# A change to a kernel

A Trainium2 kernel in Tile. Each change is traced through the code before it is run; then its result is given, and at the end why.

## The inputs

From the reference program:

~~~python
D_MODEL = 1024
BATCH = 1
SEQ = 512
DEPTH = 2
CHUNK = 64
N_A_LAYERS = DEPTH // 2
N_B_LAYERS = DEPTH - N_A_LAYERS
A_HEADS = 4
A_DV = D_MODEL // A_HEADS
A_DQK = A_DV // 2
A_QK_W = A_HEADS * A_DQK
A_V_W = A_HEADS * A_DV
A_PROJ = 2 * A_QK_W + 2 * A_V_W + 2 * A_HEADS
B_HEADS = 16
B_DH = D_MODEL // B_HEADS
B_KV_PROJ = 2 * D_MODEL + B_HEADS
Q_BLOCK = 128
D_FF = 4 * D_MODEL
EPS = 1e-6
kernel_name = "yoco_mlstm_fox_adaln_encoder"
_drawn_inputs = setup_inputs
def setup_inputs(seed: int = 0) -> dict:
    key = jax.random.key(seed)
    ks = jax.random.split(key, 17)
    f32 = jnp.float32
    nrm = lambda k, shape: jax.random.normal(k, shape, f32)
    d = D_MODEL
    return {
        "x": nrm(ks[0], (BATCH, SEQ, d)),
        "c": nrm(ks[1], (BATCH, d)),
        "ada_w": nrm(ks[2], (DEPTH, d, 6 * d)) * (0.5 * d ** -0.5),
        "ada_b": nrm(ks[3], (DEPTH, 6 * d)) * 0.02,
        "a_w_in": nrm(ks[4], (N_A_LAYERS, d, A_PROJ)) * d ** -0.5,
        "a_b_i": nrm(ks[5], (N_A_LAYERS, A_HEADS)) * 0.1,
        "a_b_f": jnp.linspace(3.0, 6.0, A_HEADS, dtype=f32)[None, :] + 0.1 * nrm(ks[6], (N_A_LAYERS, A_HEADS)),
        "a_head_gain": 1.0 + 0.02 * nrm(ks[7], (N_A_LAYERS, A_HEADS, A_DV)),
        "a_w_out": nrm(ks[8], (N_A_LAYERS, A_V_W, d)) * A_V_W ** -0.5,
        "kv_gain": 1.0 + 0.02 * nrm(ks[9], (d,)),
        "b_w_kv": nrm(ks[10], (d, B_KV_PROJ)) * d ** -0.5,
        "b_fg_bias": jnp.linspace(1.0, 5.0, B_HEADS, dtype=f32) + 0.1 * nrm(ks[11], (B_HEADS,)),
        "b_w_q": nrm(ks[12], (N_B_LAYERS, d, d)) * d ** -0.5,
        "b_w_out": nrm(ks[13], (N_B_LAYERS, d, d)) * d ** -0.5,
        "mlp_w1": nrm(ks[14], (DEPTH, d, D_FF)) * d ** -0.5,
        "mlp_w2": nrm(ks[15], (DEPTH, D_FF, d)) * D_FF ** -0.5,
        "final_gain": 1.0 + 0.02 * nrm(ks[16], (d,)),
    }
def setup_inputs(seed=0):
    import zlib
    import numpy as np
    out = dict(_drawn_inputs(seed))
    spreads = {}
    factors = {'a_b_i': 8.0, 'a_head_gain': 8.0, 'kv_gain': 8.0, 'final_gain': 2.857}
    for name, (base, spread) in spreads.items():
        noise = np.random.default_rng([zlib.crc32(name.encode()), seed]).standard_normal(out[name].shape)
        drawn = base * np.exp(spread * noise) if base else spread * noise
        out[name] = __import__('jax').numpy.asarray(drawn.astype(out[name].dtype))
    for name, factor in factors.items():
        out[name] = (out[name] * factor).astype(out[name].dtype)
    return out
~~~

## The kernel

This version passes the check below.

~~~python
from contextlib import ExitStack
import concourse.bass as bass
import concourse.tile as tile
from concourse import mybir
from concourse._compat import with_exitstack
from concourse.masks import make_identity
F32 = mybir.dt.float32
F32R = mybir.dt.float32r
BF16 = mybir.dt.bfloat16
AF = mybir.ActivationFunctionType
ALU = mybir.AluOpType
AX = mybir.AxisListType
P = 128
D = 1024
S = 512
NJ = D // P
NT = S // P
EPS = 1e-6
HA, DQK, DV = 4, 128, 256
HB, DH = 16, 64
QSCALE = DQK ** -0.5
KSCALE = DH ** -0.5
NEG = -1.0e30
GSLOT = 2 * (DV + 2)
FILL = [(2, 2, 2, 2)] * 6 + [(0, 1, 1, 1), (1, 1, 1, 0)]
MID = 5
RATES = (1.0, 1.0, 1.0, 2.8, 1.05)
C_ADAB, C_HG, C_KV, C_FG, C_C, C_GA, C_GB = 0, 96, 104, 112, 120, 128, 129
N_COLS = 130
SH1, SC1, G1, SH2, SC2, G2 = range(6)
FULL = slice(0, S)
HALF = [slice(0, 256), slice(256, 512)]
@with_exitstack
def tile_encoder(ctx: ExitStack, tc, x, cols, sel, adaw0, adaw, win, wga, woa, wkv, wgb, wq, wob, w1, w2, out):
    nc = tc.nc
    mm = nc.tensor.matmul
    act = nc.scalar.activation
    dve = nc.vector
    stt = nc.vector.scalar_tensor_tensor
    const = ctx.enter_context(tc.tile_pool(name="const", bufs=1))
    xp = ctx.enter_context(tc.tile_pool(name="xp", bufs=NJ))
    wrp = ctx.enter_context(tc.tile_pool(name="wrp", bufs=3))
    wlp = ctx.enter_context(tc.tile_pool(name="wlp", bufs=5))
    whp = ctx.enter_context(tc.tile_pool(name="whp", bufs=5))
    gp = ctx.enter_context(tc.tile_pool(name="gp", bufs=40))
    sm = ctx.enter_context(tc.tile_pool(name="sm", bufs=16))
    gw = ctx.enter_context(tc.tile_pool(name="gw", bufs=2))
    pp = ctx.enter_context(tc.tile_pool(name="pp", bufs=1, space=bass.MemoryType.PSUM))
    cnt = [0]
    def nm(s):
        cnt[0] += 1
        return f"{s}_{cnt[0]}"
    def slot(dt=F32, n=S, name="g", tag="g"):
        if tag == "g":
            return gp.tile([P, GSLOT], dt, name=nm(name), tag="g")[:, :n]
        return gp.tile([P, S], dt, name=nm(name), tag=tag, bufs=8)[:, :n]
    def temp(name="t"):
        return gp.tile([P, 256], F32, name=nm(name), tag="t", bufs=8)
    def small(n, name="s"):
        return sm.tile([P, 16], F32, name=nm(name), tag="s")[:, :n]
    turn = [0]
    def bank(name, tag):
        return pp.tile([P, S], F32, name=nm(name), tag=tag, bufs={"A": 4, "B": 3, "C": 1}[tag])
    def flip():
        turn[0] ^= 1
        return ("AAAA", "BBBC")[turn[0]]
    nc.scalar.preload_act_table_set("natural_log_exp_and_others")
    col = const.tile([P, N_COLS], F32, name="col")
    nc.sync.dma_start(col, cols)
    xt = [xp.tile([P, S], F32, name=f"x{j}", tag="x") for j in range(NJ)]
    def colv(i, n=1, p0=0, p1=P):
        return col[p0:p1, i:i + n]
    cond = const.tile([P, NJ], F32, name="cond")
    act(cond, colv(C_C, NJ), AF.Exp, scale=-1.0)
    dve.tensor_scalar(cond, cond, 1.0, None, ALU.add)
    dve.reciprocal(cond, cond)
    dve.tensor_tensor(cond, cond, colv(C_C, NJ), op=ALU.mult)
    condb = slot(n=32 * NJ, name="condb").rearrange("p (j o) -> p j o", o=32)
    dve.tensor_copy(condb, cond.rearrange("p (j o) -> p j o", o=1).broadcast_to([P, NJ, 32]))
    ident = const.tile([P, P], F32, name="ident")
    make_identity(nc, ident)
    identb = const.tile([P, P], BF16, name="identb")
    dve.tensor_copy(identb, ident)
    ones_d = const.tile([P, P], F32, name="ones_d")
    nc.gpsimd.memset(ones_d, 1.0 / D)
    ones32 = const.tile([P, 32], F32, name="ones32")
    nc.gpsimd.memset(ones32, 1.0)
    maskb = const.tile([P, P], BF16, name="maskb")
    nc.gpsimd.memset(maskb, 0.0)
    nc.gpsimd.affine_select(maskb, maskb, pattern=[[-1, P]], compare_op=ALU.is_ge, fill=NEG, base=0, channel_multiplier=1)
    eps = const.tile([P, 1], F32, name="eps")
    nc.gpsimd.memset(eps, EPS)
    one = const.tile([P, 1], F32, name="one")
    nc.gpsimd.memset(one, 1.0)
    mod = [const.tile([P, 48], F32, name=f"mod{l}") for l in range(2)]
    omsc = [const.tile([P, 16], F32, name=f"omsc{l}") for l in range(2)]
    def modc(l, v, j):
        return mod[l][:, 8 * v + j:8 * v + j + 1]
    def raw_unit(ap):
        r = wrp.tile([P, 2, S], F32, name=nm("raw"), tag="raw")
        nc.sync.dma_start(r.rearrange("p a b -> p (a b)"), ap)
        return r
    def split(dst_hi, dst_lo, src):
        nc.scalar.copy(dst_hi, src)
        dve.tensor_tensor(dst_lo, src, dst_hi.bitcast(F32), op=ALU.subtract)
    def unit(ap, quiet=False):
        r = raw_unit(ap)
        lo = wlp.tile([P, 2, S], F32R, name=nm("wlo"), tag="wlo")
        hi = whp.tile([P, 2, S], F32R, name=nm("whi"), tag="whi")
        split(hi, lo, r)
        if not quiet:
            tick()
        return hi, lo
    def ada_rows(ps, n=P):
        rows = slot(name="adarow")[0:n]
        nc.scalar.copy(rows, ps[0:n])
        return rows
    def ada_cols(rows, n=P):
        tp = bank("adaT", "C")
        for b in range(4):
            nc.tensor.transpose(tp[:, b * n:(b + 1) * n], rows[:, b * P:(b + 1) * P], ident[0:n, 0:n])
        return tp
    def ada_first(q):
        ps = bank("ada", "C")
        for kp in range(4):
            for kk in range(2):
                k = 2 * kp + kk
                c = 32 * (k % 4)
                u = slot(name="u", tag=("kt", "qt")[q % 2])
                nc.sync.dma_start(u, adaw0[q, kp, :, kk * S:kk * S + S])
                mm(ps[c:c + 32, :], condb[:, k, :], u, start=k < 4, stop=k >= 4)
        tp = ada_cols(ada_rows(ps))
        t = small(4, "adat")
        dve.tensor_reduce(t, tp.rearrange("p (b c) -> p b c", c=P)[:, :, 0:P:32], axis=AX.X, op=ALU.add)
        j = 2 * q
        dve.tensor_tensor(mod[0][:, j:j + 2], t[:, 0:2], colv(C_ADAB + j, 2), op=ALU.add)
        stt(omsc[0][:, j:j + 2], t[:, 2:4], 1.0, colv(C_ADAB + 8 + j, 2), op0=ALU.add, op1=ALU.add)
    fill = []
    def ada_dve(l, vs):
        acc, st = {}, {}
        ng = 2 * len(vs)
        n = 32 * ng
        def step(g, kp):
            if kp == 0:
                acc[g] = gp.tile([P, S], F32, name=nm("adaacc"), tag="acc", bufs=4)
            q = 2 * (6 * l + vs[0] - 2) + g
            for kk in range(2):
                k = 2 * kp + kk
                u = wrp.tile([P, S], F32, name=nm("araw"), tag="araw", bufs=2)
                nc.sync.dma_start(u, adaw[q // 4, q % 4, kp, :, kk * S:kk * S + S])
                if k == 0:
                    dve.tensor_scalar(acc[g], u, cond[:, k:k + 1], None, ALU.mult)
                else:
                    stt(acc[g], u, cond[:, k:k + 1], acc[g], op0=ALU.mult, op1=ALU.add)
        def rows():
            ps = bank("ada", "C")
            last = mm(ps[n - 32:n, :], ones32, acc[ng - 1], start=True, stop=True)
            with tc.issue_after(last.ins):
                for g in range(ng - 1):
                    mm(ps[32 * g:32 * g + 32, :], ones32, acc[g], start=True, stop=True)
            st["rows"] = ada_rows(ps, n)
        def finish():
            tp = ada_cols(st["rows"], n)
            o = 8 * vs[0]
            dve.tensor_tensor(
                mod[l][:, o:o + 4 * ng].rearrange("p (c b) -> p c b", b=4),
                tp[:, 0:4 * n].rearrange("p (b q) -> p q b", q=n)[:, 0:n:32, :],
                colv(C_ADAB + 48 * l + o, 4 * ng).rearrange("p (c b) -> p c b", b=4), op=ALU.add)
            for v in vs:
                if v in (SC1, SC2):
                    o = 8 * (v // 3)
                    dve.tensor_scalar(omsc[l][:, o:o + 8], mod[l][:, 8 * v:8 * v + 8], 1.0, None, ALU.add)
        for g in range(ng):
            for kp in range(4):
                fill.append((l, vs[0], lambda g=g, kp=kp: step(g, kp), False))
        fill.append((l, vs[0], rows, True))
        fill.append((l, vs[0], finish, True))
    rate = [0.0, 0.0]
    held = [""]
    def tick():
        rate[1] += rate[0]
        while rate[1] >= 1.0 and fill and not (fill[0][3] and "C" in held[0]):
            rate[1] -= 1.0
            fill.pop(0)[2]()
    def need(l, v):
        while fill and fill[0][:2] <= (l, v):
            fill.pop(0)[2]()
    def squares(js, sl, acc=None, add=None):
        new = temp if sl.stop - sl.start <= 256 else slot
        for j in js:
            sq = new(name="sq")
            act(sq, xt[j][:, sl], AF.Square)
            if acc is None:
                acc = sq
            else:
                (add or dve).tensor_tensor(acc, acc, sq, op=ALU.add)
        return acc
    def rstd(sl, accs, r=None):
        n = sl.stop - sl.start
        ps = bank("ms", "C")
        for i, acc in enumerate(accs):
            mm(ps[:, :n], ones_d, acc, start=i == 0, stop=i == len(accs) - 1)
        r = r if r is not None else (temp if n <= 256 else slot)(name="rstd")
        act(r, ps[:, :n], AF.Ln, bias=eps)
        act(r, r, AF.Exp, scale=-0.5)
        return r
    low = {}
    def squares_low():
        low["acc"] = squares(range(4), FULL, add=nc.gpsimd)
    def rstd_half(i, r=None, last=8):
        accs = [squares(range(4, last), HALF[i], low["acc"][:, HALF[i]])]
        if last < 8:
            accs.append(squares(range(last, 8), HALF[i]))
        return rstd(HALF[i], accs, r)
    def modulated(l, vsh, osc, r, sl, hi, lo, js=range(NJ)):
        n = sl.stop - sl.start
        new = temp if n <= 256 else slot
        for j in js:
            w = new(name="w")
            stt(w, xt[j][:, sl], omsc[l][:, osc + j:osc + j + 1], r, op0=ALU.mult, op1=ALU.mult)
            sh = modc(l, vsh, j)
            act(hi[j][:, sl], w, AF.Identity, bias=sh)
            stt(lo[j][:, sl], w, sh, hi[j][:, sl].bitcast(F32), op0=ALU.add, op1=ALU.subtract)
    def prod3(us, ps, k, m, sl, rhi, rlo):
        wh, wl = us[k // 2]
        kk = k % 2
        c = slice(m * P, (m + 1) * P)
        mm(ps[:, sl], wh[:, kk, c], rlo[k][:, sl], start=k == 0, stop=False)
        mm(ps[:, sl], wl[:, kk, c], rhi[k][:, sl], start=False, stop=False)
        mm(ps[:, sl], wh[:, kk, c], rhi[k][:, sl], start=False, stop=k == NJ - 1)
    def gemm_a(aps, rhi, rlo, evac, halves=False, tag=None, between=None, us=None, mid=None, pre=None):
        us = us or (pre["us"] if pre else [])
        def step(ps, k, m, sl):
            prod3(us, ps, k, m, sl, rhi, rlo)
        sl = HALF[0] if halves else FULL
        tg = tag or flip()
        if mid:
            tg = tg.replace("C", "A")
        held[0] = tg
        ps = [pre["ps"] if pre and m == 0 else bank("ga", tg[m]) for m in range(4)]
        for k in range(NJ):
            if mid and k == MID:
                mid()
            if len(us) <= k // 2:
                us.append(unit(aps[k // 2], mid is not None))
            for m in range(4):
                if not (pre and m == 0 and k < pre["k"]):
                    step(ps[m], k, m, sl)
        for m in range(4):
            evac(m, ps[m], sl)
        if between:
            between()
        if halves:
            sl = HALF[1]
            tg = tag or flip()
            if mid:
                tg = {"BBBC": "BBBA", "AAAA": "AAAB"}[tg]
            if between:
                for m in range(4):
                    p = bank("ga", tg[m])
                    for k in range(NJ):
                        step(p, k, m, sl)
                    evac(m, p, sl)
            else:
                ps = [bank("ga", tg[m]) for m in range(4)]
                for k in range(NJ):
                    for m in range(4):
                        step(ps[m], k, m, sl)
                for m in range(4):
                    evac(m, ps[m], sl)
    def gemm_b(aps, lhi, llo, evac, halves=False, tag=None, mid=None):
        tg = tag or flip()
        if mid:
            tg = tg.replace("C", "A")
        held[0] = tg
        us = []
        for ts in ((0, 1), (2, 3)) if halves else (range(NT),):
            ps = {t: bank("gb", tg[t]) for t in ts}
            for k in range(NJ):
                if mid and k == MID and ts[0] == 0:
                    mid()
                if len(us) <= k // 2:
                    us.append(unit(aps[k // 2]))
                wh, wl = us[k // 2]
                kk = k % 2
                for t in ts:
                    c = slice(t * P, (t + 1) * P)
                    mm(ps[t], lhi[k][:, c], wl[:, kk], start=k == 0, stop=False)
                    mm(ps[t], llo[k][:, c], wh[:, kk], start=False, stop=False)
                    mm(ps[t], lhi[k][:, c], wh[:, kk], start=False, stop=k == NJ - 1)
            for t in ts:
                evac(t, ps[t])
    def gate_weights(wg, groups):
        G = whp.tile([P, NJ, P], F32R, name=nm("G"), tag="whi")
        nc.gpsimd.memset(G.bitcast(F32), 0.0)
        n = wg.shape[2]
        gr = gw.tile([P, NJ, 16], F32, name=nm("gr"), tag="gr")[:, :, :n]
        nc.sync.dma_start(gr, wg)
        for (c0, c1, o) in groups:
            nc.scalar.copy(G[:, :, o:o + c1 - c0], gr[:, :, c0:c1])
            dve.tensor_tensor(G[:, :, 64 + o:64 + o + c1 - c0], gr[:, :, c0:c1],
                              G[:, :, o:o + c1 - c0].bitcast(F32), op=ALU.subtract)
        return G
    def gates(G, rhi, rlo):
        ps = bank("gate", "B")
        for k in range(NJ):
            mm(ps, G[:, k], rlo[k], start=k == 0, stop=False)
            mm(ps, G[:, k], rhi[k], start=False, stop=k == NJ - 1)
        lo = slot(name="glo")
        nc.scalar.copy(lo[0:64], ps[64:128])
        return ps, lo
    def neg_logf_cumsum(z, n):
        a = slot(name="az")[0:n]
        act(a, z, AF.Abs)
        act(a, a, AF.Exp, scale=-1.0)
        act(a, a, AF.Ln, bias=one[0:n])
        b = slot(name="bz")[0:n]
        act(b, z, AF.Relu, scale=-1.0)
        dve.tensor_tensor(a, a, b, op=ALU.add)
        G = slot(name="G")[0:n]
        on = slot(name="on")[0:n]
        dve.memset(on, 1.0)
        dve.tensor_tensor_scan(G, on, a, 0.0, op0=ALU.mult, op1=ALU.add)
        return G, on
    def out_proj(l, w, yh, yl, between, pre=None):
        for gi in range(2):
            def ev(m, ps, sl, gi=gi):
                j = 4 * gi + m
                stt(xt[j][:, sl], ps[:, sl], modc(l, G1, j), xt[j][:, sl], op0=ALU.mult, op1=ALU.add)
            gemm_a([w[gi, i] for i in range(4)], yh, yl, ev, halves=gi == 1, between=between if gi == 1 else None,
                   pre=None if gi else pre)
            if gi == 0:
                squares_low()
    def mlstm(l, hhi, hlo, G0, uq, between):
        qh, ql, kh, kl = [], [], [], []
        def ev_q(m, ps, sl):
            qh.append(slot(F32R, name="qh", tag="qt"))
            ql.append(slot(F32R, name="ql", tag="qt"))
            act(qh[m], ps, AF.Copy, scale=QSCALE)
            stt(ql[m], ps, QSCALE, qh[m].bitcast(F32), op0=ALU.mult, op1=ALU.subtract)
        def ev_k(m, ps, sl):
            kh.append(slot(F32R, name="kh", tag="kt"))
            kl.append(slot(F32R, name="kl", tag="kt"))
            split(kh[m], kl[m], ps)
        gemm_a([win[0, i] for i in range(4)], hhi, hlo, ev_q, tag="AAAA", us=uq)
        psg, glo = gates(G0, hhi, hlo)
        zz = slot(name="zz")
        stt(zz[0:64], psg[0:64], colv(C_GA, 1, 0, 64), glo[0:64], op0=ALU.add, op1=ALU.add)
        G, on = neg_logf_cumsum(zz[32:36], 4)
        pk = slot(name="pk")
        dve.memset(pk[0:64], 0.0)
        g = pk[0:4]
        dve.tensor_tensor(g, zz[0:4], G, op=ALU.add)
        M = slot(name="M")[0:4]
        dve.tensor_tensor_scan(M, on[0:4], g, 0.0, op0=ALU.mult, op1=ALU.max)
        e = slot(name="e")[0:4]
        dve.tensor_tensor(e, G, M, op=ALU.subtract)
        act(pk[32:36], e, AF.Exp)
        mr = slot(F32R, name="mr")
        dve.memset(mr[0:64].bitcast(F32), 0.0)
        nc.scalar.copy(mr[0:4], M)
        dve.tensor_tensor(mr[32:36], M, mr[0:4].bitcast(F32), op=ALU.subtract)
        tp = bank("gT", "C")
        for t in range(NT):
            nc.tensor.transpose(tp[:, t * 64:(t + 1) * 64], pk[0:64, t * P:(t + 1) * P], ident[0:64, 0:64])
        gc = const.tile([P, NT, 64], F32, name="gc")
        nc.scalar.copy(gc.rearrange("p t c -> p (t c)"), tp[:, :NT * 64])
        gemm_a([win[1, i] for i in range(4)], hhi, hlo, ev_k, tag="AAAA")
        rate[0] = RATES[1]
        vh, vl, sig = {}, {}, {}
        def ev_v(c):
            def f(t, ps):
                a = slot(F32R, GSLOT, name="vh").rearrange("p (h d) -> p h d", h=2)
                b = slot(F32R, GSLOT, name="vl").rearrange("p (h d) -> p h d", h=2)
                vh[t, c], vl[t, c] = a, b
                split(a[:, :, :DV], b[:, :, :DV], ps.rearrange("p (h d) -> p h d", h=2))
                for dst, val in ((a, 1.0), (b, 0.0)):
                    nc.gpsimd.affine_select(dst[:, :, DV:DV + 2], a[:, :, 0:2].bitcast(F32), pattern=[[0, 2], [0, 2]],
                                            compare_op=ALU.is_gt, fill=val, base=-1, channel_multiplier=0)
            return f
        def ev_o(c):
            def f(t, ps):
                a, s = slot(name="oa"), slot(name="os")
                act(a, ps, AF.Abs)
                dve.tensor_scalar(s, ps, 0.0, None, ALU.min)
                act(a, a, AF.Exp, scale=-1.0)
                act(a, a, AF.Ln, bias=one)
                dve.tensor_tensor(s, s, a, op=ALU.subtract)
                act(s, s, AF.Exp)
                sig[t, c] = s
            return f
        A = {}
        def scores(h):
            mb = bank("mb", "C")
            mm(mb, selr[:, h], mr[0:64], start=True, stop=True)
            for grp in ((0,), (1,), (2, 3)):
                ps = bank("sT", "B")
                W = slot(name="W")
                o = 0
                offs = []
                for j in grp:
                    n = S - j * P
                    ks = slice(j * P, (j + 1) * P)
                    q = slice(j * P, S)
                    mm(ps[:, o:o + n], kh[h][:, ks], ql[h][:, q], start=True, stop=False)
                    mm(ps[:, o:o + n], kl[h][:, ks], qh[h][:, q], start=False, stop=False)
                    mm(ps[:, o:o + n], kh[h][:, ks], qh[h][:, q], start=False, stop=True)
                    act(W[:, o:o + n], mb[:, q], AF.Exp, bias=gc[:, j, h:h + 1], scale=-1.0)
                    nc.gpsimd.affine_select(W[:, o:o + P], W[:, o:o + P], pattern=[[1, P]],
                                            compare_op=ALU.is_ge, fill=0.0, base=0, channel_multiplier=-1)
                    offs.append((j, o))
                    o += n
                dve.tensor_tensor(W[:, :o], ps[:, :o], W[:, :o], op=ALU.mult)
                ah, al = slot(F32R, name="ah"), slot(F32R, name="al")
                split(ah[:, :o], al[:, :o], W[:, :o])
                for j, oo in offs:
                    A[h, j] = (ah, al, oo)
        def mix(h):
            c, hh = h // 2, h % 2
            Dn = small(NT, "Dn")
            sq = small(NT, "ss")
            for i in range(NT):
                ps = bank("num", "B")
                n = DV + 2
                for j in range(i + 1):
                    ah, al, o = A[h, j]
                    b = slice(o + (i - j) * P, o + (i - j + 1) * P)
                    mm(ps[:, :n], ah[:, b], vl[j, c][:, hh], start=j == 0, stop=False)
                    mm(ps[:, :n], al[:, b], vh[j, c][:, hh], start=False, stop=False)
                    mm(ps[:, :n], ah[:, b], vh[j, c][:, hh], start=False, stop=j == i)
                d = slice(hh * DV, (hh + 1) * DV)
                junk = temp(name="junk")
                act(junk, ps[:, :DV], AF.Square, accum_out=sq[:, i:i + 1])
                act(Dn[:, i:i + 1], ps[:, DV:DV + 1], AF.Abs)
                dve.tensor_tensor(sig[i, c][:, d], ps[:, :DV], sig[i, c][:, d], op=ALU.mult)
            dve.tensor_tensor(Dn, Dn, gc[:, :, 32 + h], op=ALU.max)
            dve.reciprocal(Dn, Dn)
            dve.tensor_tensor(sq, sq, Dn, op=ALU.mult)
            dve.tensor_tensor(sq, sq, Dn, op=ALU.mult)
            act(sq, sq, AF.Ln, scale=1.0 / DV, bias=eps)
            act(sq, sq, AF.Exp, scale=-0.5)
            dve.tensor_tensor(sq, sq, Dn, op=ALU.mult)
            for i in range(NT):
                d = slice(hh * DV, (hh + 1) * DV)
                dve.tensor_scalar(sig[i, c][:, d], sig[i, c][:, d], sq[:, i:i + 1], None, ALU.mult)
        yh, yl = [None] * NJ, [None] * NJ
        def ytrans(h):
            for f in range(2 * h, 2 * h + 2):
                ps = bank("yT", "C")
                b = slice((f % 4) * P, (f % 4 + 1) * P)
                for i in range(NT):
                    nc.tensor.transpose(ps[:, i * P:(i + 1) * P], sig[i, h // 2][:, b], ident)
                gn = colv(C_HG + f)
                yh[f], yl[f] = slot(F32R, name="yh", tag="kt"), slot(F32R, name="yl", tag="qt")
                act(yh[f], ps, AF.Copy, scale=gn)
                stt(yl[f], ps, gn, yh[f].bitcast(F32), op0=ALU.mult, op1=ALU.subtract)
        def vg(c):
            gemm_b([win[2 + c, i] for i in range(4)], hhi, hlo, ev_v(c), tag="AAAA", halves=c == 1)
        def og(c):
            gemm_b([win[4 + c, i] for i in range(4)], hhi, hlo, ev_o(c), tag="AAAA")
        vg(0)
        scores(0)
        scores(1)
        og(0)
        mix(0)
        scores(2)
        mix(1)
        scores(3)
        og(1)
        ytrans(0)
        ytrans(1)
        vg(1)
        mix(2)
        mix(3)
        ytrans(2)
        ytrans(3)
        need(l, G1)
        rate[0] = RATES[2]
        out_proj(l, woa, yh, yl, between)
    def fox(l, khi, klo, rs, mid, between):
        V = {}
        def ev_v(c):
            def f(t, ps):
                V[t, c] = slot(name="V")
                nc.scalar.copy(V[t, c], ps)
            return f
        gemm_b([wkv[2, i] for i in range(4)], khi, klo, ev_v(0), halves=True, mid=mid)
        gemm_b([wkv[3, i] for i in range(4)], khi, klo, ev_v(1))
        psg, glo = gates(gate_weights(wgb, [(0, 16, 0)]), khi, klo)
        zz = slot(name="zz")
        stt(zz[0:16], psg[0:16], colv(C_GB, 1, 0, 16), glo[0:16], op0=ALU.add, op1=ALU.add)
        G, _ = neg_logf_cumsum(zz[0:16], 16)
        Gh, Gl = slot(F32R, name="Gh"), slot(F32R, name="Gl")
        split(Gh[0:16], Gl[0:16], G)
        oh, ol = [None] * NJ, [None] * NJ
        KF, K1, Q1 = {}, {}, {}
        def ev_k(c):
            def f(m, ps, sl):
                KF[4 * c + m] = slot(name="kf")
                nc.scalar.copy(KF[4 * c + m], ps)
            return f
        hhi, hlo = pairs("h")
        for sl, r in zip(HALF, rs):
            modulated(l, SH1, 0, r, sl, hhi, hlo)
        for c in range(2):
            gemm_a([wkv[c, i] for i in range(4)], khi, klo, ev_k(c))
        def halves(a):
            return slice(64 * a, 64 * a + 64), slice(64 - 64 * a, 128 - 64 * a)
        K2 = [[slot(F32R, name="k2", tag="kt") for _ in range(2)] for _ in range(2)]
        Q2 = [[slot(F32R, name="q2", tag="qt") for _ in range(2)] for _ in range(2)]
        for b in range(2):
            for a in range(2):
                oth = halves(a)[1]
                dve.memset(K2[b][a][oth].bitcast(F32), 0.0)
                dve.memset(Q2[b][a][oth].bitcast(F32), 1.0)
        def kprep(pr, a):
            own, oth = halves(a)
            h = 2 * pr + a
            k1, k2 = slot(F32R, name="k1", tag="kt"), K2[pr % 2][a]
            nc.scalar.copy(k1[own], KF[pr][own])
            nc.sync.dma_start(k1[oth].bitcast(F32), k1[own].bitcast(F32))
            nc.gpsimd.tensor_tensor(k2[own], KF[pr][own], k1[own].bitcast(F32), op=ALU.subtract)
            o = oth.start
            nc.sync.dma_start(k2[o:o + 1].bitcast(F32), Gh[h:h + 1].bitcast(F32))
            nc.sync.dma_start(k2[o + 1:o + 2].bitcast(F32), Gl[h:h + 1].bitcast(F32))
            K1[h] = k1
        def qproj(pr):
            st = {}
            def prod(k):
                if k == 0:
                    st["w"] = [w.rearrange("p a b -> p (a b)").rearrange("p (k m) -> p k m", m=P) for w in unit(wq[pr])]
                    st["ps"] = bank("q", "B" if pr == 1 else "C")
                wh, wl = st["w"]
                ps = st["ps"]
                mm(ps, wh[:, k], hlo[k], start=k == 0, stop=False)
                mm(ps, wl[:, k], hhi[k], start=False, stop=False)
                mm(ps, wh[:, k], hhi[k], start=False, stop=k == NJ - 1)
                if k == NJ - 1:
                    qh, ql = slot(F32R, name="qh"), slot(F32R, name="ql")
                    act(qh, ps, AF.Copy, scale=KSCALE)
                    stt(ql, ps, KSCALE, qh.bitcast(F32), op0=ALU.mult, op1=ALU.subtract)
                    for a in range(2):
                        own, oth = halves(a)
                        q1, q2 = slot(F32R, name="q1", tag="qt"), Q2[pr % 2][a]
                        for dst, src in ((q1[own], qh), (q1[oth], ql), (q2[own], qh)):
                            nc.sync.dma_start(dst.bitcast(F32), src[own].bitcast(F32))
                        Q1[2 * pr + a] = q1
            return [lambda k=k: prod(k) for k in range(NJ)]
        pre = {"us": []}
        def outp(k):
            if k == 0:
                pre["ps"] = bank("ga", "C")
            if k % 2 == 0:
                pre["us"].append(unit(wob[0, k // 2]))
            prod3(pre["us"], pre["ps"], k, 0, FULL, oh, ol)
            pre["k"] = k + 1
        LG, PT, OT = {}, {}, {}
        def logits(pr, i):
            n = (i + 1) * P
            ts = slice(i * P, n)
            for a in range(2):
                h = 2 * pr + a
                ps = bank("lg", "A")
                mm(ps[:, :n], Q1[h][:, ts], K1[h][:, :n], start=True, stop=False)
                mm(ps[:, :n], Q2[pr % 2][a][:, ts], K2[pr % 2][a][:, :n], start=False, stop=False)
                mm(ps[:, ts], identb, maskb, start=False, stop=True)
                LG[a, i] = ps
        def softmax(pr, i):
            n = (i + 1) * P
            out = []
            for a in range(2):
                mx, dn = small(1, "mx"), small(1, "dn")
                ps = LG[a, i]
                dve.tensor_reduce(mx, ps[:, :n], axis=AX.X, op=ALU.max, negate=True)
                p = temp(name="p")[:, :n] if n <= 256 else slot(name="p", n=n)
                act(p, ps[:, :n], AF.Exp, bias=mx, accum_out=dn)
                dve.reciprocal(dn, dn)
                dve.tensor_scalar(p, p, dn, None, ALU.mult)
                out.append(p)
            return out
        def transposed(pr, i, p):
            n = (i + 1) * P
            for a in range(2):
                tp = bank("pT", "B")
                for j in range(i + 1):
                    nc.tensor.transpose(tp[:, j * P:(j + 1) * P], p[a][:, j * P:(j + 1) * P], ident)
                t = temp(name="pt") if n <= 256 else slot(name="pt")
                if a:
                    nc.scalar.copy(t[:, :n], tp[:, :n])
                else:
                    dve.tensor_copy(t[:, :n], tp[:, :n])
                PT[pr, i, a] = t
        def weighted(pr, i):
            if i == 0:
                OT[pr] = bank("oT", "B")
            oT = OT[pr]
            ts = slice(i * P, (i + 1) * P)
            for j in range(i + 1):
                for a in range(2):
                    h = 2 * pr + a
                    c = (h % 8) * DH
                    mm(oT[64 * a:64 * a + 64, ts], V[j, h // 8][:, c:c + DH], PT[pr, i, a][:, j * P:(j + 1) * P],
                       start=j == 0, stop=j == i)
            if i == NT - 1:
                oh[pr], ol[pr] = slot(F32R, name="oh"), slot(F32R, name="ol")
                split(oh[pr], ol[pr], oT)
        for pr in range(2):
            for a in range(2):
                kprep(pr, a)
        queue = [f for pr in range(NJ) for f in qproj(pr)]
        for _ in range(NJ):
            queue.pop(0)()
        steps = [(pr, i) for pr in range(NJ) for i in range(NT)]
        logits(*steps[0])
        logits(*steps[1])
        for _ in range(NJ):
            queue.pop(0)()
        queue += [lambda k=k: outp(k) for k in range(6)]
        ready = softmax(*steps[0])
        for n, (pr, i) in enumerate(steps):
            p = ready
            if n + 2 < len(steps):
                logits(*steps[n + 2])
            if n + 1 < len(steps):
                ready = softmax(*steps[n + 1])
            transposed(pr, i, p)
            if n:
                weighted(*steps[n - 1])
            for _ in range(FILL[pr][i]):
                queue.pop(0)()
            if i >= 2 and pr + 2 < NJ:
                kprep(pr + 2, i - 2)
        weighted(*steps[-1])
        out_proj(l, wob, oh, ol, between, pre)
    def mlp(l, hhi, hlo, mid, between):
        for c in range(4):
            uh, ul = [], []
            def ev1(m, ps, sl):
                r = temp(name="r") if sl.stop - sl.start <= 256 else slot(name="r")
                act(r, ps[:, sl], AF.Relu)
                dve.tensor_tensor(r, r, r, op=ALU.mult)
                split(cu[m][0][:, sl], cu[m][1][:, sl], r)
            for gi in range(2):
                tg = ("kt", "qt")[gi] if c % 2 == 0 else "g"
                cu = [(slot(F32R, name="uh", tag=tg), slot(F32R, name="ul", tag=tg)) for _ in range(4)]
                uh += [a for a, _ in cu]
                ul += [b for _, b in cu]
                gemm_a([w1[l, 2 * c + gi, i] for i in range(4)], hhi, hlo, ev1, halves=c == 0 and gi == 0, mid=mid if c == 0 and gi == 0 else None)
            need(l, G2)
            rate[0] = RATES[4]
            for gi in range(2):
                def ev2(m, ps, sl, gi=gi):
                    j = 4 * gi + m
                    stt(xt[j][:, sl], ps[:, sl], modc(l, G2, j), xt[j][:, sl], op0=ALU.mult, op1=ALU.add)
                gemm_a([w2[l, c, gi, i] for i in range(4)], uh, ul, ev2, halves=c == 3 and gi == 1, between=between if c == 3 and gi == 1 else None)
                if c == 3 and gi == 0:
                    squares_low()
    def pairs(name):
        return ([slot(F32R, name=name + "h") for _ in range(NJ)], [slot(F32R, name=name + "l") for _ in range(NJ)])
    hhi, hlo = pairs("h")
    uq = []
    for j in range(NJ):
        nc.sync.dma_start(xt[j], x[:, j])
    r0 = rstd(FULL, [squares(range(7), FULL), squares((7,), FULL)])
    for q in range(4):
        ada_first(q)
        if q == 1:
            G0 = gate_weights(wga, [(0, 4, 0), (4, 8, 32)])
        uq.append(unit(win[0, q]))
        modulated(0, SH1, 0, r0, FULL, hhi, hlo, js=(2 * q, 2 * q + 1))
    selr = slot(F32R, name="selr")[0:64].rearrange("p (h m) -> p h m", h=HA)
    seld = slot(name="seld")[0:64]
    nc.sync.dma_start(seld, sel)
    nc.scalar.copy(selr.rearrange("p h m -> p (h m)"), seld)
    for l, vs in ((0, (G1, SH2)), (0, (SC2,)), (0, (G2,)), (1, (SH1, SC1)), (1, (G1, SH2)), (1, (SC2, G2))):
        ada_dve(l, vs)
    rate[0] = RATES[0]
    def norm2(l):
        t = {}
        def half(i):
            if i == 0:
                need(l, SC2)
                t["h"] = pairs("h")
            modulated(l, SH2, 8, rstd_half(i), HALF[i], *t["h"])
        return t, half
    t, half = norm2(0)
    mlstm(0, hhi, hlo, G0, uq, lambda: half(0))
    rate[0] = RATES[3]
    rs = []
    kv = []
    def kvnorm(i):
        if i == 0:
            kv.append([slot(F32R, name="kvh", tag="kt") for _ in range(NJ)])
            kv.append([slot(F32R, name="kvl", tag="qt") for _ in range(NJ)])
        sl = HALF[i]
        r = slot(name="rs", n=256)
        rs.append(rstd_half(i, r))
        for j in range(NJ):
            w = temp(name="w")
            stt(w, xt[j][:, sl], colv(C_KV + j), r, op0=ALU.mult, op1=ALU.mult)
            split(kv[0][j][:, sl], kv[1][j][:, sl], w)
    mlp(0, *t["h"], lambda: half(1), lambda: kvnorm(0))
    need(1, G2)
    t, half2 = norm2(1)
    fox(1, *kv, rs, lambda: kvnorm(1), lambda: half2(0))
    def final(i):
        sl = HALF[i]
        ws = [slot(name="o") for _ in range(4)]
        def gain(js):
            for j in js:
                act(ws[j // 2][:, 256 * (j % 2):256 * (j % 2) + 256], xt[j][:, sl], AF.Copy, scale=colv(C_FG + j))
        gain(range(7))
        rf = rstd_half(i, last=7 if i else 8)
        gain((7,))
        for jp in range(4):
            for e in range(2):
                o = ws[jp][:, 256 * e:256 * e + 256]
                (nc.gpsimd if jp == 3 else dve).tensor_tensor(o, o, rf, op=ALU.mult)
            (nc.sync, nc.scalar)[jp % 2].dma_start(out[:, 2 * jp:2 * jp + 2, sl], ws[jp].rearrange("p (e n) -> p e n", e=2))
    mlp(1, *t["h"], lambda: half2(1), lambda: final(0))
    final(1)
def _units(w):
    import numpy as np
    k, n = w.shape
    a = w.reshape(k // 256, 2, P, n // S, S).transpose(3, 0, 2, 1, 4)
    return np.ascontiguousarray(a).reshape(n // S, k // 256, P, 2 * S)
def _cols(v):
    import numpy as np
    return np.ascontiguousarray(np.asarray(v).reshape(-1, P).T)
def kernel(x, c, ada_w, ada_b, a_w_in, a_b_i, a_b_f, a_head_gain, a_w_out,
           kv_gain, b_w_kv, b_fg_bias, b_w_q, b_w_out, mlp_w1, mlp_w2, final_gain):
    import numpy as np
    import concourse.bacc as _bacc
    import concourse.tile as _tile
    from concourse import mybir as _mybir
    from concourse.bass_utils import run_bass_kernel_spmd as _run
    n = np.asarray
    x, ada_w, ada_b, a_w_in, a_w_out = n(x), n(ada_w), n(ada_b), n(a_w_in), n(a_w_out)
    b_w_kv, b_w_q, b_w_out, mlp_w1, mlp_w2 = n(b_w_kv), n(b_w_q), n(b_w_out), n(mlp_w1), n(mlp_w2)
    f32 = np.float32
    gcols = np.zeros((P, 2), f32)
    gcols[0:4, 0] = n(a_b_i)[0]
    gcols[32:36, 0] = n(a_b_f)[0]
    gcols[0:16, 1] = n(b_fg_bias)
    cols = np.concatenate([_cols(ada_b[0]), _cols(ada_b[1]), _cols(n(a_head_gain)[0].reshape(-1)), _cols(kv_gain),
                           _cols(final_gain), _cols(n(c)[0]), gcols], axis=1)
    sel = np.zeros((64, HA, P), f32)
    for h in range(HA):
        sel[h, h] = 1.0
        sel[32 + h, h] = 1.0
    def gate_w(w):
        return np.ascontiguousarray(w.reshape(NJ, P, -1).transpose(1, 0, 2))
    arrays = {
        "x": np.ascontiguousarray(x[0].T.reshape(NJ, P, S).transpose(1, 0, 2)),
        "cols": np.ascontiguousarray(cols),
        "sel": sel.reshape(64, HA * P),
        "adaw0": _units(ada_w[0][:, :2048].reshape(D, 2, 4, 256).transpose(0, 2, 1, 3).reshape(D, 2048)),
        "adaw": np.concatenate([_units(ada_w[0][:, 2048:]), _units(ada_w[1])]).reshape(5, 4, 4, P, 2 * S),
        "win": _units(a_w_in[0][:, :3072]),
        "wga": gate_w(a_w_in[0][:, 3072:]),
        "woa": _units(a_w_out[0]),
        "wkv": _units(b_w_kv[:, :2048]),
        "wgb": gate_w(b_w_kv[:, 2048:]),
        "wq": np.ascontiguousarray(b_w_q[0].reshape(NJ, P, NJ, P).transpose(2, 1, 0, 3)).reshape(NJ, P, NJ * P),
        "wob": _units(b_w_out[0]),
        "w1": np.stack([_units(mlp_w1[l]) for l in range(2)]),
        "w2": np.stack([np.stack([_units(mlp_w2[l][1024 * i:1024 * (i + 1)]) for i in range(4)]) for l in range(2)]),
    }
    nc = _bacc.Bacc("TRN2", target_bir_lowering=False, num_devices=1)
    args, feed = [], {}
    for name, a in arrays.items():
        feed[f"in_{name}_dram"] = a
        args.append(nc.dram_tensor(f"in_{name}_dram", a.shape, _mybir.dt.from_np(a.dtype), kind="ExternalInput").ap())
    args.append(nc.dram_tensor("out_0_dram", (P, NJ, S), _mybir.dt.float32, kind="ExternalOutput").ap())
    with _tile.TileContext(nc) as tc:
        tile_encoder(tc, *args)
    r = _run(nc, [feed], core_ids=[0])
    got = np.asarray(r.results[0]["out_0_dram"])
    return np.ascontiguousarray(got.transpose(1, 0, 2).reshape(D, S).T).reshape(1, S, D)
~~~

## The check

Each version is built for the chip and then run in the instruction-level simulator with its race detector on. The run must end, and the outputs must be finite and agree with the reference within bounds. A version can fail by a data race, a semaphore race, a deadlock, NaN or inf, wrong values, a read of memory that it has not written, or a refusal by the build. The simulator fills memory that was never written with NaN and refuses most reads of bytes that still belong to an earlier tile. Tile gives a tile its slot at its first write; tiles of one tag take their slots in the order in which the code first writes them, while other ready work may be reordered; a deadlock over slots is found when the kernel is built. The race detector takes semaphore waits and drains, with what follows from them, as order. Queue order serves between TensorE's matmuls and transposes, except in the row-tile case below; on another engine it does not order a compute instruction's write after an earlier compute instruction's read, whatever the distance. It also counts as data races, when nothing orders them, two engines on one PSUM bank and 32-partition quadrant, reads included; two matmuls from different row tiles of one tiling mode into one bank and quadrant; and two Pool instructions in which different Q7 cores both read or both write the same 16 partitions, the cores being counted from each operand's start partition. A wait on an engine's compute instruction covers its earlier compute instructions. Most reads of SBUF or PSUM bytes last written under another tensor's name are refused, padding included.

## Change 1, to the kernel above

~~~diff
--- before.py
+++ after.py
@@ -6,7 +6,6 @@
 from concourse.masks import make_identity
 F32 = mybir.dt.float32
 F32R = mybir.dt.float32r
-BF16 = mybir.dt.bfloat16
 AF = mybir.ActivationFunctionType
 ALU = mybir.AluOpType
 AX = mybir.AxisListType
@@ -20,7 +19,7 @@
 HB, DH = 16, 64
 QSCALE = DQK ** -0.5
 KSCALE = DH ** -0.5
-NEG = -1.0e30
+POS = 1.0e30
 GSLOT = 2 * (DV + 2)
 FILL = [(2, 2, 2, 2)] * 6 + [(0, 1, 1, 1), (1, 1, 1, 0)]
 MID = 5
@@ -42,7 +41,7 @@
     wrp = ctx.enter_context(tc.tile_pool(name="wrp", bufs=3))
     wlp = ctx.enter_context(tc.tile_pool(name="wlp", bufs=5))
     whp = ctx.enter_context(tc.tile_pool(name="whp", bufs=5))
-    gp = ctx.enter_context(tc.tile_pool(name="gp", bufs=40))
+    gp = ctx.enter_context(tc.tile_pool(name="gp", bufs=39))
     sm = ctx.enter_context(tc.tile_pool(name="sm", bufs=16))
     gw = ctx.enter_context(tc.tile_pool(name="gw", bufs=2))
     pp = ctx.enter_context(tc.tile_pool(name="pp", bufs=1, space=bass.MemoryType.PSUM))
@@ -79,15 +78,13 @@
     dve.tensor_copy(condb, cond.rearrange("p (j o) -> p j o", o=1).broadcast_to([P, NJ, 32]))
     ident = const.tile([P, P], F32, name="ident")
     make_identity(nc, ident)
-    identb = const.tile([P, P], BF16, name="identb")
-    dve.tensor_copy(identb, ident)
     ones_d = const.tile([P, P], F32, name="ones_d")
     nc.gpsimd.memset(ones_d, 1.0 / D)
     ones32 = const.tile([P, 32], F32, name="ones32")
     nc.gpsimd.memset(ones32, 1.0)
-    maskb = const.tile([P, P], BF16, name="maskb")
-    nc.gpsimd.memset(maskb, 0.0)
-    nc.gpsimd.affine_select(maskb, maskb, pattern=[[-1, P]], compare_op=ALU.is_ge, fill=NEG, base=0, channel_multiplier=1)
+    mask = const.tile([P, S], F32, name="mask")
+    nc.gpsimd.memset(mask, 0.0)
+    nc.gpsimd.affine_select(mask[:, S - P:], mask[:, S - P:], pattern=[[-1, P]], compare_op=ALU.is_ge, fill=POS, base=0, channel_multiplier=1)
     eps = const.tile([P, 1], F32, name="eps")
     nc.gpsimd.memset(eps, EPS)
     one = const.tile([P, 1], F32, name="one")
@@ -512,7 +509,7 @@
             for a in range(2):
                 oth = halves(a)[1]
                 dve.memset(K2[b][a][oth].bitcast(F32), 0.0)
-                dve.memset(Q2[b][a][oth].bitcast(F32), 1.0)
+                dve.memset(Q2[b][a][oth].bitcast(F32), -1.0)
         def kprep(pr, a):
             own, oth = halves(a)
             h = 2 * pr + a
@@ -537,8 +534,8 @@
                 mm(ps, wh[:, k], hhi[k], start=False, stop=k == NJ - 1)
                 if k == NJ - 1:
                     qh, ql = slot(F32R, name="qh"), slot(F32R, name="ql")
-                    act(qh, ps, AF.Copy, scale=KSCALE)
-                    stt(ql, ps, KSCALE, qh.bitcast(F32), op0=ALU.mult, op1=ALU.subtract)
+                    act(qh, ps, AF.Copy, scale=-KSCALE)
+                    stt(ql, ps, -KSCALE, qh.bitcast(F32), op0=ALU.mult, op1=ALU.subtract)
                     for a in range(2):
                         own, oth = halves(a)
                         q1, q2 = slot(F32R, name="q1", tag="qt"), Q2[pr % 2][a]
@@ -562,44 +559,45 @@
                 h = 2 * pr + a
                 ps = bank("lg", "A")
                 mm(ps[:, :n], Q1[h][:, ts], K1[h][:, :n], start=True, stop=False)
-                mm(ps[:, :n], Q2[pr % 2][a][:, ts], K2[pr % 2][a][:, :n], start=False, stop=False)
-                mm(ps[:, ts], identb, maskb, start=False, stop=True)
+                mm(ps[:, :n], Q2[pr % 2][a][:, ts], K2[pr % 2][a][:, :n], start=False, stop=True)
                 LG[a, i] = ps
         def softmax(pr, i):
             n = (i + 1) * P
             out = []
             for a in range(2):
                 mx, dn = small(1, "mx"), small(1, "dn")
-                ps = LG[a, i]
-                dve.tensor_reduce(mx, ps[:, :n], axis=AX.X, op=ALU.max, negate=True)
                 p = temp(name="p")[:, :n] if n <= 256 else slot(name="p", n=n)
-                act(p, ps[:, :n], AF.Exp, bias=mx, accum_out=dn)
+                dve.tensor_tensor_reduce(p, LG[a, i][:, :n], mask[:, S - n:], 1.0, POS, ALU.add, ALU.min, mx)
+                act(p, p, AF.Exp, bias=mx, scale=-1.0, accum_out=dn)
                 dve.reciprocal(dn, dn)
                 dve.tensor_scalar(p, p, dn, None, ALU.mult)
                 out.append(p)
             return out
         def transposed(pr, i, p):
-            n = (i + 1) * P
+            e = slice(i % 2 * P, i % 2 * P + P)
             for a in range(2):
                 tp = bank("pT", "B")
                 for j in range(i + 1):
                     nc.tensor.transpose(tp[:, j * P:(j + 1) * P], p[a][:, j * P:(j + 1) * P], ident)
-                t = temp(name="pt") if n <= 256 else slot(name="pt")
-                if a:
-                    nc.scalar.copy(t[:, :n], tp[:, :n])
-                else:
-                    dve.tensor_copy(t[:, :n], tp[:, :n])
-                PT[pr, i, a] = t
+                if i % 2 == 0:
+                    PT[pr, a] = [slot(name="pt").rearrange("p (j q) -> p j q", j=2) for _ in range(i // 2 + 1)]
+                for jp, t in enumerate(PT[pr, a]):
+                    js = slice(2 * jp, min(2 * jp + 2, i + 1))
+                    src = tp[:, js.start * P:js.stop * P].rearrange("p (j q) -> p j q", q=P)
+                    if a:
+                        nc.scalar.copy(t[:, 0:js.stop - js.start, e], src)
+                    else:
+                        dve.tensor_copy(t[:, 0:js.stop - js.start, e], src)
         def weighted(pr, i):
-            if i == 0:
+            if i == 1:
                 OT[pr] = bank("oT", "B")
             oT = OT[pr]
-            ts = slice(i * P, (i + 1) * P)
             for j in range(i + 1):
+                q0 = P * max(j - i + 1, 0)
                 for a in range(2):
                     h = 2 * pr + a
                     c = (h % 8) * DH
-                    mm(oT[64 * a:64 * a + 64, ts], V[j, h // 8][:, c:c + DH], PT[pr, i, a][:, j * P:(j + 1) * P],
+                    mm(oT[64 * a:64 * a + 64, (i - 1) * P + q0:(i + 1) * P], V[j, h // 8][:, c:c + DH], PT[pr, a][j // 2][:, j % 2, q0:],
                        start=j == 0, stop=j == i)
             if i == NT - 1:
                 oh[pr], ol[pr] = slot(F32R, name="oh"), slot(F32R, name="ol")
@@ -624,7 +622,7 @@
             if n + 1 < len(steps):
                 ready = softmax(*steps[n + 1])
             transposed(pr, i, p)
-            if n:
+            if n and not i % 2:
                 weighted(*steps[n - 1])
             for _ in range(FILL[pr][i]):
                 queue.pop(0)()
~~~

### Trace

1. The diff, hunk by hunk.
- `BF16` is removed and `NEG` becomes `POS = 1.0e30`.
- `gp` goes from 40 to 39 buffers of tag "g".
- `identb` and `maskb` are removed. `mask` [P, 512] F32 is added: zero, with a triangle in the last 128 columns.
- The Q2 opposite halves are filled with -1.0.
- The Q scale becomes `-KSCALE` in both `qh` and `ql`.
- `logits` loses its mask matmul, and the Q2/K2 matmul gets `stop=True`.
- `softmax` uses `tensor_tensor_reduce` and an in-place Exp with `scale=-1.0`.
- `transposed` writes [P, 2, 256] tiles of tag "g" under the key `PT[pr, a]`.
- `weighted` handles two query blocks at a time, allocates `oT` at i == 1 and is called only at even i, plus once after the loop.

2. Names. Does anything still use `BF16`, `NEG`, `identb` or `maskb`? Apart from the `affine_select` that set up `maskb`, also removed, `identb` and `maskb` were read only in the removed `mm(ps[:, ts], identb, maskb, ...)`, `NEG` only in the old `affine_select`, and `BF16` only in the two removed tiles. Nothing is left dangling.

3. Sign of the logits. Q1 holds -qh in its own half and -ql in the other, and K1 holds kh in both. Q2 own is -qh against k2 own. Q2 opposite is -1.0 against rows Gh, Gl and zeros. The sum is -(q·k + G), so every term is negated once. The new `stop=True` falls on the last matmul of the group, after `start=True` over the same `[:, :n]`. This is consistent.

4. Mask alignment. For i=0, n=128 gives `mask[:, 384:]`, the triangle. For i=1, `mask[:, 256:]` is 128 zero columns and then the triangle. For i=3 it is the whole tile. The `affine_select` keeps 0 where p - m >= 0 and puts 1e30 where the key lies after the query. The memset covers all 512 columns before any read, so no mask byte is unwritten.

5. Softmax arithmetic. `p` = -logit + mask, and `mx` = min over the row starting from POS, which is -max(logit) because the diagonal is always kept. Exp(-p + mx) = exp(logit - max). Masked entries give exp(-1e30) = 0. 1e30 fits in fp32. The in-place Exp waits for the DVE write through Tile, and `accum_out=dn` comes from that Exp. No infinity arises.

6. Operand legality. The DVE instruction reads one PSUM tensor and one SBUF tensor, starts at partition 0 for both and writes SBUF. The Trainium skill's PSUM page allows at most one PSUM tensor input, and there is one. The builder's argument order for `tensor_tensor_reduce` is not printed; out, in0, in1, scale, initial value, op0, op1, accumulator fits the call. The bank of tag A is released once the DVE read finishes, since Exp now reads SBUF.

7. Space. The g pool loses 516*4 = 2064 bytes per partition, padded to 2080, the two bf16 tiles lose 512, and `mask` adds 2048. The total shrinks.

8. Slots of tag "g". At pr=3, i=2 the program-order count is V 8, Gh/Gl 2, h 16, KF 3, oh/ol 6, which is 35. Add p for (3,3), 2, and the new PT tiles, 4: 41 against 39. Does that close a cycle? The fourth PT tile is the blocked one. The transposes of p for (3,3) need only B banks and finished, normalised p tiles. Of the three B banks, one is held by the a=1 transpose output awaiting its copy and one by `oT`. The third serves (3,3) a=0. Its copies go into tiles already allocated, after which it can serve a=1. Both p slots are then free, giving 39. `kprep(5, 1)` can also run early and free a KF slot. So ready work can relieve the pressure. At i=3, `qh`/`ql` can wait on the matmuls of `weighted(3, 3)`, which need no new g slot. A deadlock is not shown by these lines.

9. Layout within a pair. For i=0, `e` = 0:128, one slot, js = 0:1, writing t0[:, 0, 0:128]. For i=1, `e` = 128:256, js = 0:2, writing t0[:, 0:2, 128:256]. For i=3, both tiles get columns 128:256 of both j. In `weighted(pr, 1)`, j=0 has q0=0 and reads t0[:, 0, 0:256], while j=1 has q0=128 and reads t0[:, 1, 128:256]. In `weighted(pr, 3)`, j=2 has q0=0 and reads t1[:, 0, :], and j=3 reads t1[:, 1, 128:]. The gaps t0[:, 1, 0:128] (first pair) and t1[:, 1, 0:128] (second pair) are never read, provided the tiles are those of the right pair.

10. PSUM bits in `oT`. The i=1 group covers columns 0:256 and the i=3 group 256:512, one after the other. The second `start` clears only bits, not finished data. The halves a=0 and a=1 lie in different quadrants. The narrower last matmul adds onto bits set by the wider ones. The sums would be correct.

11. Which tiles does `weighted` find? The key is `(pr, a)` with no i in it, and the list is replaced at every even i: `if i % 2 == 0: PT[pr, a] = [...]`. The loop calls `transposed(pr, i, p)` first and then `if n and not i % 2: weighted(*steps[n - 1])`.
- n=0 (0,0): PT[0,a] = [t0], columns 0:128 of j=0 written. No `weighted`.
- n=1 (0,1): columns 128:256 of j=0 and 1 written. No `weighted`.
- n=2 (0,2): `transposed` binds PT[0,a] = [u0, u1], both new. It writes u0[:, 0:2, 0:128] and u1[:, 0, 0:128]. Then `weighted(0, 1)` looks up PT[0,a][0] and gets u0, not t0.

12. Following that read: the first matmul, j=0, a=0, takes `PT[0,0][0][:, 0, 0:]` = u0[:, 0, 0:256]. Columns 0:128 are query block 2's weights, already the wrong ones. Columns 128:256 of u0 are first written by `transposed(0, 3)` at n=3, later in program order. Tile sees that write as one after a read and holds it behind the matmul. The j=1 read, u0[:, 1, 128:256], is unwritten too. No schedule can put the data there first.

13. What do those bytes hold? u0 sits in a recycled g slot, last written under an earlier tile's name, or in one never written. The simulator refuses reads of the former and has filled the latter with NaN. Either way the operand is not this tile's data.

14. The other call, at i=0 of the next pr. `weighted(pr - 1, 3)` uses PT[pr-1, a], which `transposed(pr, 0)` does not replace, so it is correct. The same holds for the last call, `weighted(7, 3)`. The fault is in all eight `weighted(pr, 1)` calls.

15. Weighing. The sign change, the mask and the fused reduction close. Slot pressure at 39 is a possible build deadlock, but reordering relieves it. The lookup in step 11 fails on every schedule and is met at the first pair of the attention loop, before any wrong value could be compared. The forecast is a read of bytes that the new `pt` tile has not had written.

Verdict before the run: it reads memory that it has not written, or goes out of bounds (chance of passing: 3 in 100).

### Result

The version deadlocked.

~~~text
DeadlockException: Deadlock detected!
Tile araw_360_1677 (needed by I-1678, InstDMACopy from kernel.py::147) is waiting for a slot of tag 'araw' of pool 'wrp' (bufs=2); all of that tag's slots are held by araw_355_1653, araw_356_1656.
Tile adaacc_354_1652 (needed by I-1655, InstTensorScalarPtr from kernel.py::149) is waiting for a slot of tag 'acc' of pool 'gp' (bufs=4); all of that tag's slots are held by adaacc_131_563, adaacc_164_728, adaacc_223_995, adaacc_302_1388.
Tile os_242_1135 (needed by I-1137, InstTensorScalarPtr from kernel.py::382) is waiting for a slot of tag 'g' of pool 'gp' (bufs=39); all of that tag's slots are held by ah_193_909, ah_197_921, ah_201_938, ah_206_952, ah_210_964, ah_214_981, al_194_910, al_198_922, al_202_939, al_207_953, al_211_965, al_215_982, hh_2_122, hh_3_123, hh_4_124, hh_5_125, hh_6_126, hh_7_127, hh_8_128, hh_9_129, hl_10_130, hl_11_131, hl_12_132, hl_13_133, hl_14_134, hl_15_135, hl_16_136, hl_17_137, mr_122_542, oa_241_1134, selr_98_382, vh_182_867, vh_184_875, vh_186_883, vh_188_891, vl_183_868, vl_185_876, vl_187_8 [cut]
Tile whi_349_1625 (needed by I-1626, InstTensorCopy from kernel.py::101) is waiting for a slot of tag 'whi' of pool 'whp' (bufs=5); all of that tag's slots are held by whi_301_1385, whi_307_1422, whi_312_1458, whi_317_1494, whi_344_1600.
Tile num_257_1201 (needed by I-1202, InstMatmult from kernel.py::425) is waiting for a slot of tag 'B' of pool 'pp' (bufs=3); all of that tag's slots are held by num_251_1168, num_253_1176, num_255_1187.
Tile mb_282_1335 (needed by I-1336, InstMatmult from kernel.py::392) is waiting for a slot of tag 'C' of pool 'pp' (bufs=1); all of that tag's slots are held by mb_259_1229.
Tile gb_295_1378 (needed by I-1395, InstMatmult from kernel.py::285) is waiting for a slot of tag 'A' of pool 'pp' (bufs=4); all of that tag's slots are held by gb_216_985, gb_217_986, gb_218_987, gb_219_988.
[cut]
~~~

## Trying a fix

The message lists 39 "g" slots, its list cut near the end. Counted from the code: h pairs 16, `selr`, `mr`, first `vh`/`vl` 8, `ah`/`al` of `scores(0)` and `scores(1)` 12, and `oa_241`: 39. `os_242`, the first `sig`, needs a fortieth. Without it `num_251`, `num_253` and `num_255` keep the B banks, so `num_257`, the last block of `mix(0)`, cannot run and release head 0's six slots. `bufs=39` set this off. Forty slots are needed, but a constant `mask` costs 2048 bytes against 512 removed; tag "acc", idle once `need(1, G2)` has run, can hold it in `fox`. Step 11 separately found the `PT` fault: `weighted` must run before `transposed` replaces the lists. Swapping them also releases the old pair first.

~~~diff
--- before.py
+++ after.py
@@ -42,5 +42,5 @@
     wlp = ctx.enter_context(tc.tile_pool(name="wlp", bufs=5))
     whp = ctx.enter_context(tc.tile_pool(name="whp", bufs=5))
-    gp = ctx.enter_context(tc.tile_pool(name="gp", bufs=39))
+    gp = ctx.enter_context(tc.tile_pool(name="gp", bufs=40))
     sm = ctx.enter_context(tc.tile_pool(name="sm", bufs=16))
     gw = ctx.enter_context(tc.tile_pool(name="gw", bufs=2))
@@ -83,7 +83,4 @@
     ones32 = const.tile([P, 32], F32, name="ones32")
     nc.gpsimd.memset(ones32, 1.0)
-    mask = const.tile([P, S], F32, name="mask")
-    nc.gpsimd.memset(mask, 0.0)
-    nc.gpsimd.affine_select(mask[:, S - P:], mask[:, S - P:], pattern=[[-1, P]], compare_op=ALU.is_ge, fill=POS, base=0, channel_multiplier=1)
     eps = const.tile([P, 1], F32, name="eps")
     nc.gpsimd.memset(eps, EPS)
@@ -476,4 +473,7 @@
         out_proj(l, woa, yh, yl, between)
     def fox(l, khi, klo, rs, mid, between):
+        mask = gp.tile([P, S], F32, name="mask", tag="acc", bufs=4)
+        nc.gpsimd.memset(mask, 0.0)
+        nc.gpsimd.affine_select(mask[:, S - P:], mask[:, S - P:], pattern=[[-1, P]], compare_op=ALU.is_ge, fill=POS, base=0, channel_multiplier=1)
         V = {}
         def ev_v(c):
@@ -622,7 +622,7 @@
             if n + 1 < len(steps):
                 ready = softmax(*steps[n + 1])
-            transposed(pr, i, p)
             if n and not i % 2:
                 weighted(*steps[n - 1])
+            transposed(pr, i, p)
             for _ in range(FILL[pr][i]):
                 queue.pop(0)()
~~~

The fortieth slot lets the first `os` be written, as in the passing kernel, and the total space ends 512 bytes per partition below that kernel's. Each `weighted` call now reads the lists of its own pair. The main risk is the attention loop: at late `pr` four `pt` tiles and two `p` tiles compete with h and oh/ol for 40 slots, which closes only through reordering over the B banks. The fused reduction has also not yet been simulated. Chance of passing: 73 in 100.

The patched version passed the check.

The pass confirms that forty slots suffice in `mlstm` and in the attention loop; the patched version was not run on a chip. The patch cures the deadlock. It gives up the change's saving of one "g" slot and keeps the rest, with `mask` moved to tag "acc". The swap of `weighted` and `transposed` was not run without the other edits, so no run shows the `PT` fault by itself.

## Why change 1 failed

The rule comes from the message and the task text: a tile that finds its tag's slots all held waits, and a cycle of such waits stops the build. Before the change `bufs=40` left exactly one slot for `os` after `oa`, so the first block of `mix(0)` could drain its bank.

For the second fault the rule is the task text's too: most reads of a tile's bytes that were not written under its own name are refused. A Python lookup binds the tile at the moment the code is traced, so `weighted` has to come before the lists in `PT` are replaced.

On a chip. The build stops while the instructions are being ordered, so no program exists and nothing reaches a chip.

The trace in hindsight. Step 8 went wrong. It tested 39 slots only in `fox` and let "ready work can relieve the pressure" stand for the whole kernel. Its own count also does not give "The fourth PT tile is the blocked one": 35 and the two p tiles leave two of 39 slots, so the third PT tile is the first to wait. Step 7 treated the drop from 40 as a space saving. No step counted tag "g" in `mlstm`, whose code is unchanged but shares the pool. Adding 16 + 12 + 8 + 2 before `ev_o`, then its two tiles, gives 40, and following `num` through `bufs={"A": 4, "B": 3, "C": 1}` shows that no relief comes.

Step 15 repeated that reordering relieves the slot pressure and ranked the read first, although a slot deadlock is found before any instruction runs.

The second fault, in steps 11 to 13, is plain in the code, but the first run stopped before it. The patched version does not have it, because `weighted(pr, 1)` comes before `transposed(pr, 2)` replaces `PT[pr, a]`. The cycle that step 8 suspected in `fox` was not tested at 39 slots; at 40 the build finds none.

To carry over. When a change lowers the `bufs` of a shared pool or adds live tiles to one of its tags, count the live tiles of that tag in every phase that uses it, unchanged ones included, and check at the peak whether the tiles that could be freed wait on anything that the blocked work holds, such as the PSUM banks here.
